# Reworked start phase: pivoted single-pass layer norm, inputs in a short-lived pool, and deeper, finer-grained prefetch of the modulation weights

A Trainium2 kernel in Tile, reviewed for correctness before it was run.

## The reference

~~~python
import math
import jax, jax.numpy as jnp
from jax import lax
import numpy as np
D_MODEL = 2048
BATCH = 1
SEQ = 256
DEPTH = 1
DEC_BATCH = 8
DEC_SEQ = 4
PAST_LEN = 2048
PAGE_SIZE = 128
A_WIDTH = D_MODEL // 2
N_HEADS_A = 4
DV_A = A_WIDTH // N_HEADS_A
DK_A = DV_A // 2
B_WIDTH = D_MODEL - A_WIDTH
DK_B = 128
N_HEADS_B = B_WIDTH // DK_B
DV_B = B_WIDTH // N_HEADS_B
D_FF = 5504
CONV_W = 3
CHUNK = 64
EPS = 1e-5
ALPHA = (2 * DEPTH) ** 0.25
BETA = (8 * DEPTH) ** -0.25
PROJ_SIZES = (N_HEADS_A * DK_A, N_HEADS_A * DK_A, A_WIDTH, N_HEADS_A, N_HEADS_A, A_WIDTH,
              N_HEADS_B * DK_B, N_HEADS_B * DK_B, B_WIDTH, B_WIDTH)
D_IN = sum(PROJ_SIZES)
kernel_name = 'hymba_mlstm_hgrn2_convffn_deepnorm_adaln_step'
def _split(z, sizes):
    out = []
    start = 0
    for s in sizes:
        out.append(z[..., start:start + s])
        start += s
    return out
def layer_norm(x, g=None, b=None):
    xf = x.astype(jnp.float32)
    mu = jnp.mean(xf, axis=-1, keepdims=True)
    var = jnp.mean(jnp.square(xf - mu), axis=-1, keepdims=True)
    y = (xf - mu) * lax.rsqrt(var + EPS)
    if g is not None:
        y = y * g.astype(jnp.float32) + b.astype(jnp.float32)
    return y.astype(x.dtype)
def _head_rms(h, g):
    hn = h * lax.rsqrt(jnp.mean(jnp.square(h), axis=-1, keepdims=True) + EPS)
    return hn.reshape(h.shape[0], h.shape[1], -1) * g.astype(jnp.float32)
def _to_chunks(t, L):
    B, T, H, d = t.shape
    return t.reshape(B, T // L, L, H, d).transpose(1, 0, 3, 2, 4)
def _from_chunks(t):
    NC, B, H, L, d = t.shape
    return t.transpose(1, 0, 3, 2, 4).reshape(B, NC * L, H, d)
def _mlstm_chunk(carry, xs):
    C, n, m = carry
    q, k, v, logi, logf = xs
    L = q.shape[2]
    b = jnp.cumsum(logf, axis=-1)
    causal = jnp.tril(jnp.ones((L, L), dtype=bool))
    D = jnp.where(causal, b[..., :, None] - b[..., None, :] + logi[..., None, :], -jnp.inf)
    inter = b + m[..., None]
    m_t = jnp.maximum(inter, jnp.max(D, axis=-1))
    w_inter = jnp.exp(inter - m_t)
    S = jnp.einsum('bhtd,bhsd->bhts', q, k) * jnp.exp(D - m_t[..., None])
    num = w_inter[..., None] * jnp.einsum('bhtd,bhde->bhte', q, C) + jnp.einsum('bhts,bhse->bhte', S, v)
    den = w_inter * jnp.einsum('bhtd,bhd->bht', q, n) + jnp.sum(S, axis=-1)
    h = num / jnp.maximum(jnp.abs(den), jnp.exp(-m_t))[..., None]
    dec_end = b[..., -1:] - b + logi
    inter_end = b[..., -1] + m
    m_new = jnp.maximum(inter_end, jnp.max(dec_end, axis=-1))
    wk = jnp.exp(dec_end - m_new[..., None])
    sc = jnp.exp(inter_end - m_new)
    C_new = sc[..., None, None] * C + jnp.einsum('bhs,bhsd,bhse->bhde', wk, k, v)
    n_new = sc[..., None] * n + jnp.einsum('bhs,bhsd->bhd', wk, k)
    return (C_new, n_new, m_new), h
def _hgrn2_chunk(S, xs):
    q, k, logf, v = xs
    L = q.shape[2]
    b = jnp.cumsum(logf, axis=2)
    causal = jnp.tril(jnp.ones((L, L), dtype=bool))
    dec = jnp.where(causal[:, :, None], b[:, :, :, None, :] - b[:, :, None, :, :], -jnp.inf)
    A = jnp.einsum('bhtd,bhtsd,bhsd->bhts', q, jnp.exp(dec), k)
    o = jnp.einsum('bhtd,bhde->bhte', q * jnp.exp(b), S) + jnp.einsum('bhts,bhse->bhte', A, v)
    wk = k * jnp.exp(b[:, :, -1:] - b)
    S_new = jnp.exp(b[:, :, -1])[..., None] * S + jnp.einsum('bhsd,bhse->bhde', wk, v)
    return S_new, o
def _layer(x, c, C0, n0, m0, S0, buf0, lb, w_ada, b_ada, w_in, b_gate_a, norm_a, norm_b,
           w_out, ln1_g, ln1_b, w_up, conv_w, conv_b, w_down, ln2_g, ln2_b):
    B, T, _ = x.shape
    L = math.gcd(T, CHUNK)
    f32 = jnp.float32
    mod = jax.nn.silu(c) @ w_ada + b_ada
    sh1, sc1, g1, sh2, sc2, g2 = jnp.split(mod[:, None, :], 6, axis=-1)
    h = layer_norm(x) * (1 + sc1) + sh1
    z = (h @ w_in).astype(f32)
    qa, ka, va, ia, fa, oa, fb, qb, vb, gb = _split(z, PROJ_SIZES)
    qa = qa.reshape(B, T, N_HEADS_A, DK_A) * DK_A ** -0.5
    ka = ka.reshape(B, T, N_HEADS_A, DK_A)
    va = va.reshape(B, T, N_HEADS_A, DV_A)
    logi = ia + b_gate_a[0].astype(f32)
    logf = jax.nn.log_sigmoid(fa + b_gate_a[1].astype(f32))
    xs_a = (_to_chunks(qa, L), _to_chunks(ka, L), _to_chunks(va, L),
            _to_chunks(logi[..., None], L)[..., 0], _to_chunks(logf[..., None], L)[..., 0])
    (C1, n1, m1), ha = lax.scan(_mlstm_chunk, (C0.astype(f32), n0.astype(f32), m0.astype(f32)), xs_a)
    ya = _head_rms(_from_chunks(ha), norm_a) * jax.nn.sigmoid(oa)
    lbh = lb.astype(f32).reshape(N_HEADS_B, DK_B)
    fb = fb.reshape(B, T, N_HEADS_B, DK_B)
    logfb = jnp.log(lbh + (1 - lbh) * jax.nn.sigmoid(fb))
    kb = (1 - lbh) * jax.nn.sigmoid(-fb)
    qb = qb.reshape(B, T, N_HEADS_B, DK_B)
    vb = vb.reshape(B, T, N_HEADS_B, DV_B)
    xs_b = (_to_chunks(qb, L), _to_chunks(kb, L), _to_chunks(logfb, L), _to_chunks(vb, L))
    S1, hb = lax.scan(_hgrn2_chunk, S0.astype(f32), xs_b)
    yb = _head_rms(_from_chunks(hb), norm_b) * jax.nn.silu(gb)
    mix = jnp.concatenate([ya, yb], axis=-1).astype(x.dtype) @ w_out
    x1 = layer_norm(ALPHA * x + g1 * mix, ln1_g, ln1_b)
    h2 = layer_norm(x1) * (1 + sc2) + sh2
    a, u = jnp.split(h2 @ w_up, 2, axis=-1)
    ext = jnp.concatenate([buf0.astype(a.dtype), a], axis=1)
    conv = conv_b
    for j in range(CONV_W):
        conv = conv + conv_w[j] * ext[:, j:j + T]
    ff = (jax.nn.gelu(conv, approximate=False) * u) @ w_down
    x2 = layer_norm(ALPHA * x1 + g2 * ff, ln2_g, ln2_b)
    dt = x.dtype
    return x2, (C1.astype(dt), n1.astype(dt), m1.astype(dt), S1.astype(dt), ext[:, T:].astype(dt))
def setup_inputs(seed: int = 0) -> dict:
    key = jax.random.key(seed)
    ks = jax.random.split(key, 26)
    nrm = jax.random.normal
    f32 = jnp.float32
    d_inv = D_MODEL ** -0.5
    inp = {}
    inp['x_prompt'] = nrm(ks[0], (BATCH, SEQ, D_MODEL), f32)
    inp['x_sample'] = nrm(ks[1], (DEC_BATCH, DEC_SEQ, D_MODEL), f32)
    inp['state_mlstm_C'] = 0.5 * nrm(ks[2], (DEPTH, DEC_BATCH, N_HEADS_A, DK_A, DV_A), f32)
    inp['state_mlstm_n'] = nrm(ks[3], (DEPTH, DEC_BATCH, N_HEADS_A, DK_A), f32)
    inp['state_mlstm_m'] = 0.5 * nrm(ks[4], (DEPTH, DEC_BATCH, N_HEADS_A), f32)
    inp['state_hgrn_S'] = 0.5 * nrm(ks[5], (DEPTH, DEC_BATCH, N_HEADS_B, DK_B, DV_B), f32)
    inp['cache_ffn_conv'] = 0.7 * nrm(ks[6], (DEPTH, DEC_BATCH, CONV_W - 1, D_FF), f32)
    inp['c_prompt'] = nrm(ks[7], (BATCH, D_MODEL), f32)
    inp['c_sample'] = nrm(ks[8], (DEC_BATCH, D_MODEL), f32)
    inp['hgrn_lb_logits'] = 0.5 * nrm(ks[9], (DEPTH + 1, N_HEADS_B * DK_B), f32)
    inp['w_ada'] = 0.5 * d_inv * nrm(ks[10], (DEPTH, D_MODEL, 6 * D_MODEL), f32)
    inp['b_ada'] = 0.02 * nrm(ks[11], (DEPTH, 6 * D_MODEL), f32)
    inp['w_in'] = d_inv * nrm(ks[12], (DEPTH, D_MODEL, D_IN), f32)
    i_bias = 0.1 * nrm(ks[13], (DEPTH, 1, N_HEADS_A), f32)
    f_bias = 3.0 + 3.0 * jax.random.uniform(ks[14], (DEPTH, 1, N_HEADS_A), f32)
    inp['b_gate_a'] = jnp.concatenate([i_bias, f_bias], axis=1)
    inp['norm_a'] = 1.0 + 0.02 * nrm(ks[15], (DEPTH, A_WIDTH), f32)
    inp['norm_b'] = 1.0 + 0.02 * nrm(ks[16], (DEPTH, B_WIDTH), f32)
    inp['w_out'] = BETA * d_inv * nrm(ks[17], (DEPTH, D_MODEL, D_MODEL), f32)
    inp['ln1_g'] = 1.0 + 0.02 * nrm(ks[18], (DEPTH, D_MODEL), f32)
    inp['ln1_b'] = 0.02 * nrm(ks[19], (DEPTH, D_MODEL), f32)
    inp['w_up'] = BETA * d_inv * nrm(ks[20], (DEPTH, D_MODEL, 2 * D_FF), f32)
    inp['conv_w'] = CONV_W ** -0.5 * nrm(ks[21], (DEPTH, CONV_W, D_FF), f32)
    inp['conv_b'] = 0.02 * nrm(ks[22], (DEPTH, D_FF), f32)
    inp['w_down'] = BETA * D_FF ** -0.5 * nrm(ks[23], (DEPTH, D_FF, D_MODEL), f32)
    inp['ln2_g'] = 1.0 + 0.02 * nrm(ks[24], (DEPTH, D_MODEL), f32)
    inp['ln2_b'] = 0.02 * nrm(ks[25], (DEPTH, D_MODEL), f32)
    return inp
def reference(x_prompt, x_sample, state_mlstm_C, state_mlstm_n, state_mlstm_m, state_hgrn_S,
              cache_ffn_conv, c_prompt, c_sample, hgrn_lb_logits, w_ada, b_ada, w_in, b_gate_a,
              norm_a, norm_b, w_out, ln1_g, ln1_b, w_up, conv_w, conv_b, w_down, ln2_g, ln2_b):
    lb_all = jnp.cumsum(jax.nn.softmax(hgrn_lb_logits.astype(jnp.float32), axis=0), axis=0)
    Bp = x_prompt.shape[0]
    dt = x_prompt.dtype
    yp, ys = x_prompt, x_sample
    sp_list, ss_list = [], []
    for l in range(DEPTH):
        params = (lb_all[l], w_ada[l], b_ada[l], w_in[l], b_gate_a[l], norm_a[l], norm_b[l], w_out[l],
                  ln1_g[l], ln1_b[l], w_up[l], conv_w[l], conv_b[l], w_down[l], ln2_g[l], ln2_b[l])
        yp, sp = _layer(yp, c_prompt,
                        jnp.zeros((Bp, N_HEADS_A, DK_A, DV_A), dt), jnp.zeros((Bp, N_HEADS_A, DK_A), dt),
                        jnp.zeros((Bp, N_HEADS_A), dt), jnp.zeros((Bp, N_HEADS_B, DK_B, DV_B), dt),
                        jnp.zeros((Bp, CONV_W - 1, D_FF), dt), *params)
        ys, ss = _layer(ys, c_sample, state_mlstm_C[l], state_mlstm_n[l], state_mlstm_m[l],
                        state_hgrn_S[l], cache_ffn_conv[l], *params)
        sp_list.append(sp)
        ss_list.append(ss)
    C_p = jnp.stack([s[0] for s in sp_list])
    n_p = jnp.stack([s[1] for s in sp_list])
    m_p = jnp.stack([s[2] for s in sp_list])
    S_p = jnp.stack([s[3] for s in sp_list])
    conv_p = jnp.stack([s[4] for s in sp_list])
    C_s = jnp.stack([s[0] for s in ss_list])
    n_s = jnp.stack([s[1] for s in ss_list])
    m_s = jnp.stack([s[2] for s in ss_list])
    S_s = jnp.stack([s[3] for s in ss_list])
    conv_s = jnp.stack([s[4] for s in ss_list])
    return (yp, ys, C_p, n_p, m_p, S_p, conv_p, C_s, n_s, m_s, S_s, conv_s)
_first_inputs = setup_inputs
def setup_inputs(seed=0):
    import zlib
    import numpy as np
    out = dict(_first_inputs(seed))
    spreads = {}
    factors = {'cache_ffn_conv': 22.88,
     'norm_a': 200.0,
     'norm_b': 192.402,
     'ln1_g': 22.686,
     'ln1_b': 23.423,
     'conv_b': 200.0,
     'ln2_g': 22.24,
     'ln2_b': 21.746,
     'conv_w': 2.729}
    for name, (base, spread) in spreads.items():
        noise = np.random.default_rng([zlib.crc32(name.encode()), seed]).standard_normal(out[name].shape)
        drawn = base * np.exp(spread * noise) if base else spread * noise
        out[name] = __import__('jax').numpy.asarray(drawn.astype(out[name].dtype))
    for name, factor in factors.items():
        out[name] = (out[name] * factor).astype(out[name].dtype)
    return out
_narrow_inputs = setup_inputs
def setup_inputs(seed=0):
    out = dict(_narrow_inputs(seed))
    wider = {'norm_a': 4.92,
     'norm_b': 4.01,
     'ln1_g': 3.17,
     'ln1_b': 3.17,
     'conv_b': 6.07,
     'ln2_g': 3.14,
     'ln2_b': 3.14}
    for name, times in wider.items():
        mean = out[name].mean()
        out[name] = (mean + times * (out[name] - mean)).astype(out[name].dtype)
    return out
_drawn_inputs = setup_inputs
def setup_inputs(seed=0):
    import zlib
    import numpy as np
    out = dict(_drawn_inputs(seed))
    spreads = {}
    factors = {}
    for name, (base, spread) in spreads.items():
        noise = np.random.default_rng([zlib.crc32(name.encode()), seed]).standard_normal(out[name].shape)
        drawn = base * np.exp(spread * noise) if base else spread * noise
        out[name] = __import__('jax').numpy.asarray(drawn.astype(out[name].dtype))
    for name, factor in factors.items():
        out[name] = (out[name] * factor).astype(out[name].dtype)
    return out
~~~

## The kernel before

This version passed the check below.

Parts that the change does not touch are left out, as marked.

~~~python
from contextlib import ExitStack
import numpy as np
import concourse.bacc as bacc
import concourse.bass as bass
import concourse.tile as tile
from concourse import mybir
from concourse.bass_utils import run_bass_kernel_spmd
F32 = mybir.dt.float32
F32R = mybir.dt.float32r
U8 = mybir.dt.uint8
AF = mybir.ActivationFunctionType
ALU = mybir.AluOpType
PSUM = bass.MemoryType.PSUM
P = 128
D = 2048
KT = 16
TP = 256
NB = 8
TS = 4
T = TP + NB * TS
SP0 = T - P
HA, HB = 4, 8
DVA = 256
DFF = 5504
NF = DFF // P
EPS = 1e-5
ALPHA = 2.0 ** 0.25
BIG = 3.0e38
GK = 8
NT = 73
NL = 3
NH = 4
NR = 7
NQ = 5
NA = 7
BATCH = 4
NS = 4
RATE = 1.3
RA = 2
NPRE = 12
AD0 = 176
UNITS = (2, 2, 0, 4)
FILL = (2, 0, 2, 1, 2)
WIDTH = 3
SPACING = 5
KG = (2, 2, 4, 4, 4)
ADA_K = (2, 2, 2, 2, 4, 4)
NSPLIT = 28
NUP = 3
LEVELS = (1, 2, 4, 8, 16, 32, 64)
CHUNKS = (15, 14, 14)
PK = {}
_o = 0
for _n, _w in (("b_ada", 96), ("norm_a", 8), ("norm_b", 8), ("ln1_g", 16), ("ln1_b", 16), ("ln2_g", 16),
               ("ln2_b", 16), ("conv_w", 3 * NF), ("conv_b", NF), ("lb", 16)):
    PK[_n] = (_o, _o + _w)
    _o += _w
NPK = _o
CC = {}
TW = 96
_o = 0
for _n, _w in (("ident", P), ("i4", 32), ("bm3", NB), ("cap", 416)):
    CC[_n] = (_o, _o + _w)
    _o += _w
NCC = _o
def _constants():
    c = np.zeros((P, NCC), np.float32)
    def put(name, a):
        c[: a.shape[0], CC[name][0]:CC[name][1]] = a
    p = np.arange(P)
    put("ident", np.eye(P, dtype=np.float32))
    t = np.arange(TP)
    tok = SP0 + p
    ts = TP + np.arange(NB * TS)
    same = (tok[:, None] >= TP) & ((tok[:, None] - TP) // TS == (ts[None, :] - TP) // TS)
    ok = np.concatenate([p[:, None] <= t[None, :], p[:, None] <= p[None, :],
                         same & (tok[:, None] <= ts[None, :])], 1)
    put("cap", np.where(ok, BIG, -BIG).astype(np.float32))
    put("bm3", ((p[:, None] % 32) // TS == np.arange(NB)[None, :]).astype(np.float32))
    put("i4", np.tile(np.eye(32, dtype=np.float32), (4, 1)))
    first = np.zeros(T, bool)
    first[TP::TS] = True
    rows = np.zeros((HA, 2, T), np.float32)
    rows[:, 0] = np.where(first, 0.0, 1.0)
    rows[:, 1] = np.where(first, -BIG, 0.0)
    lm = np.zeros((P, len(LEVELS), T // 2), np.float32)
    for i, m in enumerate(LEVELS):
# ... lines 88 to 90 left out
        lm[:, i, :P] = np.tile(pair(p[:, None], r[None, :]), (1, 2))
# ... lines 92 to 95 left out
WIN_ORDER = []
for _g in range(4):
    WIN_ORDER += [("a", _g), ("b", 2 * _g), ("b", 2 * _g + 1)]
Y_ORDER = [k for kind, h in WIN_ORDER for k in ((2 * h, 2 * h + 1) if kind == "a" else (8 + h,))]
O_QA, O_KA, O_VA, O_IA, O_FA, O_OA, O_FB, O_QB, O_VB, O_GB = (
# ... lines 101 to 105 left out
def _ada_units():
    u, k = [], 0
    for n in ADA_K:
        u.append([16 * m + k + q for m in range(2) for q in range(n)])
        k += n
    return u + [[16 * m + 8 * z + q for q in range(8)] for m in range(2, 6) for z in range(2)]
UNITS_ADA = _ada_units()
STEPS_ADA = [(u, g) for u, f in enumerate(UNITS_ADA) for g in range(2 * len(f))]
class K:
    def __init__(self, ctx, tc, i, o):
        self.ctx, self.tc, self.nc, self.i, self.o = ctx, tc, tc.nc, i, o
        self.n = 0
    def nm(self, s):
        self.n += 1
        return f"{s}_{self.n}"
    def tt(self, out, a, b, op, eng=None):
        (eng or self.nc.vector).tensor_tensor(out=out, in0=a, in1=b, op=op)
    def stt(self, out, a, s, b, op0, op1):
        self.nc.vector.scalar_tensor_tensor(out=out, in0=a, scalar=s, in1=b, op0=op0, op1=op1)
    def tsc(self, out, a, s1, s2, op0, op1=None, eng=None):
        kw = {} if op1 is None else {"op1": op1}
        (eng or self.nc.vector).tensor_scalar(out=out, in0=a, scalar1=s1, scalar2=s2, op0=op0, **kw)
    def act(self, out, a, f, **kw):
        self.nc.scalar.activation(out, a, f, **kw)
    def mm(self, out, lhsT, rhs, start, stop, **kw):
        self.nc.tensor.matmul(out, lhsT, rhs, start=start, stop=stop, **kw)
    def ps(self, w, tag="sd"):
        return self.psum.tile([P, w], F32, tag=tag, name=self.nm(tag), bufs={"mm": 2, "ad": 1, "sd": 5}[tag])
    def t288(self, dt=F32):
        return self.misc.tile([P, T], dt, tag="t", name=self.nm("t"), bufs=NT)
    def pk(self, name, j, n=1):
        a = PK[name][0] + j
        return self.pks[:, a:a + n]
    def cst(self, name, rows=P):
        a, b = CC[name]
        return self.cs[:rows, a:b]
    def split(self, src, hi=None, lo=None):
        hi = self.t288(F32R) if hi is None else hi
        lo = self.t288(F32R) if lo is None else lo
        self.nc.scalar.copy(hi, src)
        self.tt(lo, src, hi.bitcast(F32), ALU.subtract)
        return hi, lo
    def queue_weights(self):
# ... lines 149 to 159 left out
        for c, nk in enumerate(CHUNKS):
            for n in range(2 * max(j, NUP), 2 * (j + nk)):
                q += [i["w_up_b"][n - 2 * NUP][:, z * GK:(z + 1) * GK] for z in range(2)]
            j += nk
# ... lines 164 to 167 left out
    def load_to(self, n):
        while len(self.w_raw) < min(n, len(self.wq)):
            src = self.wq[len(self.w_raw)]
            raw = self.wp.tile([P, 1024], F32, tag="raw", name=self.nm("raw"), bufs=NR)
            w = int(np.prod(src.shape[1:]))
            self.nc.sync.dma_start(raw[:, :w], src.rearrange("p a c -> p (a c)") if len(src.shape) == 3
                                   else src.rearrange("p a b c -> p (a b c)"))
            self.w_raw.append((raw, w))
    def high_to(self, n):
        while len(self.w_hi) < min(n, len(self.wq)):
            self.load_to(len(self.w_hi) + 1)
            raw, w = self.w_raw[len(self.w_hi)]
            hi = self.wp.tile([P, 1024], F32R, tag="whi", name=self.nm("whi"), bufs=NH)
            self.nc.scalar.copy(hi[:, :w], raw[:, :w])
            self.w_hi.append(hi)
    def low_to(self, n):
        while len(self.w_lo) < min(n, len(self.wq)):
            self.high_to(len(self.w_lo) + 1)
            (raw, w), hi = self.w_raw[len(self.w_lo)], self.w_hi[len(self.w_lo)]
            lo = self.wp.tile([P, 1024], F32R, tag="raw", name=self.nm("wlo"), bufs=NR)
            self.tt(lo[:, :w], raw[:, :w], hi[:, :w].bitcast(F32), ALU.subtract)
            self.w_lo.append(lo)
    def granule(self):
        n = self.w_used
        self.w_used += 1
        self.low_to(n + NL - 1)
        self.high_to(n + NH - 1)
        self.load_to(n + NQ)
        return self.w_hi[n], self.w_lo[n]
    def products(self, ps, hl, c0, xs, first, last, w=P):
        hi, lo = hl
        for q, (xh, xl) in enumerate(xs):
            c = slice(c0 + q * w, c0 + (q + 1) * w)
            self.mm(ps, hi[:, c], xh, first and q == 0, False)
            self.mm(ps, hi[:, c], xl, False, False)
            self.mm(ps, lo[:, c], xh, False, last and q == len(xs) - 1)
    def project(self, xs):
        ps = self.ps(T, "mm")
        for k in range(0, len(xs), GK):
            part = xs[k:k + GK]
            self.products(ps, self.granule(), 0, part, k == 0, k + GK >= len(xs))
            self.slot()
        return ps
    def tick(self):
        for g in list(self.bg):
            if next(g, self) is self:
                self.bg.remove(g)
    def slot(self):
        self.tick()
        self.credit += self.rate
        self.ada_batch()
        self.since += 1
        for g in list(self.active):
            if next(g, self) is self:
                self.active.remove(g)
    def later(self, *fs):
        def run():
            for f in fs:
                f()
                yield
        self.bg.append(run())
    def settle(self):
        while self.bg:
            self.tick()
    def ada_load(self, n):
        while len(self.ad_raw) < min(n, self.ad_limit):
            s = len(self.ad_raw)
            ahead = 0 <= s - AD0 < NPRE
            if not ahead and s >= (self.ad_n if s < AD0 else max(self.ad_n, AD0 + NPRE)) + NA:
                break
            if ahead:
                raw = self.pre.tile([P, 1024], F32, tag="apre", name=self.nm("apre"), bufs=NPRE)
            else:
                raw = self.wp.tile([P, 1024], F32, tag="araw", name=self.nm("araw"), bufs=NA)
            self.nc.sync.dma_start(raw, self.i["w_ada"][s])
            self.ad_raw.append(raw)
    def ada_batch(self):
        while self.credit >= BATCH:
            self.credit -= BATCH
            for _ in range(BATCH):
                self.ada_step()
    def ada_step(self):
        s = self.ad_n
        if s >= self.ad_stop:
            return
        self.ad_n += 1
        self.ada_load(s + NA)
        raw, (u, g) = self.ad_raw[s], STEPS_ADA[s]
        w = 32 * len(UNITS_ADA[u])
        nk = 256 // w
        if g == 0:
            if self.ad_pend is not None and self.ad_pend[0]:
                next(self.ad_pend[1])
            self.ad_ps = self.ps(w, self.ad_tag if u % 2 else "ad")
        for z in range(nk):
            k = nk * g + z
            for q in range(4):
                c = (4 * z + q) * w
                self.mm(self.ad_ps[32 * q:32 * q + 32], self.csp[:, k, :], raw[:, c:c + w], k == 0, k == KT - 1)
        if k == KT - 1:
            self.ad_pend = [True, None]
            self.ad_pend[1] = self.ada_finish(u, self.ad_ps, self.ad_pend)
            self.bg.append(self.ad_pend[1])
    def ada_finish(self, u, ps, pend):
        f = UNITS_ADA[u]
        n = len(f)
        tr = self.misc.tile([P, 256], F32, tag="adsb", name=self.nm("adsb"), bufs=2)[:, :32 * n]
        self.nc.vector.transpose(out=tr, in_=ps)
        pend[0] = False
        tr = tr.rearrange("p (q r) -> p q r", r=32)[:, :, 0:9]
        while f:
            j, which = f[0], f[0] // KT
            m = sum(1 for x in f if x // KT == which)
            self.stt(self.mod[:, j:j + m, :], tr[:, :m], 1.0 if which in (1, 4) else 0.0,
                     self.pk("b_ada", j, m).unsqueeze(2).to_broadcast([P, m, 9]), ALU.add, ALU.add)
            f, tr = f[m:], tr[:, m:]
            if which == 1:
                for k in range(j - KT, j - KT + m):
                    self.bg.append(self.hidden(k))
        yield
    def mp(self, which, n):
        return self.mod[:, 16 * which + n, 0:1]
    def ms(self, which, n):
# ... lines 291 to 294 left out
    def rstd_of(self, v, pool=False):
# ... lines 296 to 298 left out
        if pool:
            eng = self.nc.gpsimd
            self.tt(q, r, v, ALU.mult, eng=eng)
            self.tt(q, q, r, ALU.mult, eng=eng)
            self.tsc(q, q, -0.5, 1.5, ALU.mult, ALU.add, eng=eng)
            self.tt(r, r, q, ALU.mult, eng=eng)
            return r
        self.tt(q, r, v, ALU.mult)
        self.stt(q, q, -0.5, r, ALU.mult, ALU.mult)
        self.stt(r, q, 1.5, r, ALU.add, ALU.mult)
        return r
    def colsum(self, ps, t, k, n):
        j = 32 * (k % 4)
        self.mm(ps[j:j + 32], self.ones[:, :32], t, k < 4, k >= n - 4)
    def total(self, ps):
        sb = self.t288()
        self.nc.scalar.copy(sb, ps)
        out = self.ps(T)
        self.mm(out, self.ones, sb, True, True)
        return out
    def log1pexp(self, src):
        e = self.t288()
        self.act(e, src, AF.Abs)
        self.act(e, e, AF.Exp, scale=-1.0)
        self.act(e, e, AF.Ln, bias=1.0)
        return e
    def run(self):
        nc, tc, ctx, i = self.nc, self.tc, self.ctx, self.i
        self.misc = ctx.enter_context(tc.tile_pool(name="misc", bufs=1))
        self.wp = ctx.enter_context(tc.tile_pool(name="wp", bufs=1))
        self.psum = ctx.enter_context(tc.tile_pool(name="psum", bufs=1, space=PSUM))
        one = self.misc.tile
        self.cs = one([P, NCC], F32, name="cs")
        self.pks = one([P, NPK], F32, name="pks")
        self.mod = one([P, 96, 9], F32, name="mod")
        self.csp = one([P, KT, 32], F32, name="csp")
        self.lm = one([P, len(LEVELS), T // 2], U8, name="lm")
        self.ones = one([P, P], F32, name="ones")
        nc.gpsimd.memset(self.ones, 1.0)
        self.onesr = one([P, P], F32R, name="onesr")
        nc.gpsimd.tensor_copy(self.onesr, self.ones)
        self.eps = one([P, 1], F32, name="eps")
        nc.gpsimd.memset(self.eps, EPS)
        nc.scalar.preload_act_table_set("natural_log_exp_and_others")
        self.queue_weights()
        self.active, self.bg, self.since, self.credit, self.rate = [], [], 99, 0.0, 0.0
        self.ad_raw, self.ad_n, self.ad_pend, self.h = [], 0, None, []
        self.ad_stop, self.ad_limit, self.ad_tag = AD0 - 4, AD0, "sd"
        self.start()
        self.mixer()
        self.tail()
    def start(self):
        nc, i = self.nc, self.i
        ct = self.t288()[:, :KT * 9].rearrange("p (k c) -> p k c", c=9)
        nc.sync.dma_start(ct, i["ct"])
        xs = self.xs = [self.t288() for _ in range(KT)]
        for k in range(KT):
            nc.sync.dma_start(xs[k], i["xt"][:, k, :])
        self.ada_load(NA)
        a, b = CC["cap"][0], PK["b_ada"][1]
        nc.sync.dma_start(self.cs[:, :a], i["cst"][:, :a])
        nc.sync.dma_start(self.pks[:, :b], i["pk"][:, :b])
        nc.gpsimd.memset(self.csp, 0.0)
        e = self.t288()[:, :KT * 9].rearrange("p (k c) -> p k c", c=9)
        self.act(e, ct, AF.Abs)
        self.act(e, e, AF.Exp, scale=-1.0)
        self.act(e, e, AF.Ln, bias=1.0)
        self.stt(e, ct, 0.0, e, ALU.min, ALU.subtract)
        self.act(e, e, AF.Exp)
        self.tt(self.csp[:, :, 0:9], ct, e, ALU.mult)
        sm = self.ps(T)
        for k in range(KT):
            self.colsum(sm, xs[k], k, KT)
        mu = self.t288()
        self.tsc(mu, self.total(sm), 1.0 / (32 * D), None, ALU.mult)
        self.ada_step()
        self.ada_step()
        sq = self.ps(T)
        for k in range(KT):
            self.tt(xs[k], xs[k], mu, ALU.subtract, eng=nc.gpsimd if k % 3 == 2 else None)
            s = self.t288()
            if k % 4 == 3:
                self.tt(s, xs[k], xs[k], ALU.mult)
            else:
                self.act(s, xs[k], AF.Square)
            self.colsum(sq, s, k, KT)
            if k % 4 == 1:
                self.ada_step()
        var = self.t288()
        self.tsc(var, self.total(sq), 1.0 / (32 * D), EPS, ALU.mult, ALU.add)
        self.rx = self.rstd_of(var)
        self.h = []
        self.z = [self.t288() for _ in range(NSPLIT)]
        self.load_to(2)
        for _ in range(2):
            self.tick()
            self.ada_step()
        k0, done = 0, 0
        for g, ks in enumerate(KG[:-1]):
            while len(self.h) < k0 + ks:
                self.tick()
            nj = GK // ks
            for p in range(NSPLIT // nj):
                hl = self.granule()
                for j in range(nj):
                    ps = self.ps(T, "sd" if j % 2 else "mm")
                    self.products(ps, hl, j * ks * P, self.h[k0:k0 + ks], True, True)
                    self.tick()
                    self.bg.append(self.partial(self.z[nj * p + j], ps, g == 0))
                self.credit += 2 if done < 14 or done % 3 == 0 else 1
                self.ada_batch()
                done += 1
            k0 += ks
        while len(self.h) < KT:
            self.tick()
    def partial(self, a, ps, first):
        if first:
            self.nc.scalar.copy(a, ps)
        else:
            self.tt(a, a, ps, ALU.add)
        yield
    def hidden(self, k):
        x = self.xs[k]
        hf = self.t288()
        self.tt(x, x, self.rx, ALU.mult)
        self.tsc(hf[:, :TP], x[:, :TP], self.mp(1, k), self.mp(0, k), ALU.mult, ALU.add)
        self.tt(self.smp(hf), self.smp(x), self.ms(1, k), ALU.mult)
        self.tt(self.smp(hf), self.smp(hf), self.ms(0, k), ALU.add)
        yield
        self.h.append(self.split(hf))
    def mixer(self):
        nc, i = self.nc, self.i
        self.y = [None] * KT
        with self.tc.tile_pool(name="side", bufs=1) as side:
            self.side = side
            self.qm = []
            for j in range(2):
                t = side.tile([P, NB, 32], F32, name=f"qm{j}")
                nc.gpsimd.memset(t, 0.0)
                self.qm.append(t)
            self.nq = 0
            a, b = CC["cap"][0], PK["b_ada"][1]
            nc.sync.dma_start(self.cs[:, a:], i["cst"][:, a:])
            nc.sync.dma_start(self.pks[:, b:], i["pk"][:, b:])
            lmf = side.tile([P, len(LEVELS), T // 2], F32, tag="km", name="lmf", bufs=1)
            nc.sync.dma_start(lmf, i["lm"].rearrange("p (a b) -> p a b", b=T // 2))
            nc.gpsimd.tensor_copy(self.lm, lmf)
            self.hgrn_lb()
            self.ad_tag = "ad"
            hl = self.granule()
            ps = self.ps(T, "mm")
            self.products(ps[:64], hl, 0, self.h, True, True, w=64)
            g = self.gates(ps)
            self.active.append(g)
            todo = []
            pend = [(kh, len(head_cols(*kh))) for kh in WIN_ORDER]
            have = []
            def ready(t):
                have.append(t)
                kh, n = pend[0]
                if len(have) == n:
                    todo.append((self.mlstm if kh[0] == "a" else self.hgrn, kh[1], list(have)))
                    have.clear()
                    pend.pop(0)
            def feed():
                if todo and g not in self.active and len(self.active) < WIDTH and self.since >= SPACING:
                    f, h, zs = todo.pop(0)
                    self.active.append(f(h, zs))
                    self.since = 0
            for p in range(NSPLIT // 2):
                hl = self.granule()
                for j in range(2):
                    ps = self.ps(T, "mm")
                    self.products(ps, hl, j * 512, self.h[12:], True, True)
                    self.tick()
                    self.later(lambda a=self.z[2 * p + j], ps=ps: (self.tt(a, a, ps, ALU.add), ready(a)))
                feed()
# ... lines 476 to 487 left out
            def residual(n):
                while len(self.r) < min(n, KT):
                    x = self.t288()
                    nc.sync.dma_start(x, i["xt"][:, len(self.r), :])
                    self.r.append(x)
            def first(x, ps, n):
                nc.scalar.mul(x, x, ALPHA)
                self.gated(x, ps, 2, n)
            for n in range(KT):
                residual(n + RA)
                ps = self.project([self.y[k] for k in Y_ORDER[:GK]])
                self.later(lambda x=self.r[n], ps=ps, n=n: first(x, ps, n))
            self.bg.append(self.constants())
            for p in range(KT // 2):
                hl = self.granule()
                for j in range(2):
                    ps = self.ps(T, "mm")
                    self.products(ps, hl, j * 512, [self.y[k] for k in Y_ORDER[8:12]], True, True)
                    self.tick()
                    self.later(lambda n=2 * p + j, ps=ps: self.gated(self.r[n], ps, 2, n))
                self.slot()
# ... lines 509 to 512 left out
    def hgrn_lb(self):
        side = self.side
        self.lb = side.tile([P, HB], F32, name="lb")
        self.lb1 = side.tile([P, HB], F32, name="lb1")
        m = side.tile([P, HB], F32, name="lbm")
        e = side.tile([P, 2 * HB], F32, name="lbe")
        self.tt(m, self.pk("lb", 0, HB), self.pk("lb", HB, HB), ALU.max)
        for q in range(2):
            self.tt(e[:, q * HB:(q + 1) * HB], self.pk("lb", q * HB, HB), m, ALU.subtract)
        self.act(e, e, AF.Exp)
        self.tt(m, e[:, :HB], e[:, HB:], ALU.add)
        self.nc.vector.reciprocal(m, m)
        self.tt(self.lb, e[:, :HB], m, ALU.mult)
        self.tsc(self.lb1, self.lb, -1.0, 1.0, ALU.mult, ALU.add)
    def gates(self, ps):
        nc, i, side = self.nc, self.i, self.side
        H = HA
        row = lambda: self.t288()[:H]
        bg = side.tile([64, 1], F32, name="bg")
        nc.gpsimd.dma_start(bg, i["bg"])
        m0 = side.tile([H, NB], F32, name="m0")
# ... lines 534 to 537 left out
        rp = side.tile([H, T + 72], F32, name="rp")
        em = row()
        self.rows2 = rows2 = side.tile([64, 2 * T + 72], F32R, name="rows2")
        self.selr = side.tile([64, H], F32R, name="selr")
        nc.gpsimd.tensor_copy(self.selr, self.cst("i4", 64)[:, :H])
        self.tsc(rows2, self.cst("cap", 64)[:, 0:1].to_broadcast([64, 2 * T + 72]), 0.0, None, ALU.mult)
        logi, xf, e, u, L = row(), row(), row(), row(), row()
        self.tsc(logi, ps[0:H], bg[0:H], None, ALU.add)
        self.tsc(xf, ps[32:32 + H], bg[32:32 + H], None, ALU.add)
        self.act(e, xf, AF.Abs)
        self.act(e, e, AF.Exp, scale=-1.0)
        yield
        self.tsc(u, e, 1.0, None, ALU.add)
        self.act(L, u, AF.Ln)
        self.stt(e, u, 1.0, e, ALU.subtract, ALU.subtract)
        self.act(u, L, AF.Exp, scale=-1.0)
        yield
        self.tt(e, e, u, ALU.mult)
        self.tt(L, L, e, ALU.subtract)
        self.stt(xf, xf, 0.0, L, ALU.min, ALU.subtract)
        b, g, gm, M = row(), row(), row(), row()
        nc.vector.tensor_tensor_scan(out=b, data0=rmul, data1=xf, initial=0.0, op0=ALU.mult, op1=ALU.add)
        yield
        self.tt(g, logi, b, ALU.subtract)
        nc.vector.tensor_copy(gm, g)
        self.tt(self.smp(gm)[:, :, 0], self.smp(g)[:, :, 0], m0, ALU.max)
        nc.vector.tensor_tensor_scan(out=M, data0=radd, data1=gm, initial=0.0, op0=ALU.add, op1=ALU.max)
        yield
        r4 = rp
        self.tsc(r4[:, :T], M, -1.0, None, ALU.mult)
        bc = lambda ap: ap.unsqueeze(2).to_broadcast([H, NB, TS])
        self.tt(r4[:, T:T + 32].rearrange("p (b t) -> p b t", t=TS), bc(m0), self.smp(M), ALU.subtract)
        self.tt(r4[:, T + 32:T + 40], m0, self.smp(M)[:, :, TS - 1], ALU.subtract)
        self.act(r4[:, T:T + 40], r4[:, T:T + 40], AF.Exp)
        mt = row()
# ... lines 573 to 575 left out
        wk = row()
        self.tsc(wk[:, :TP], g[:, :TP], M[:, TP - 1:TP], None, ALU.subtract)
        self.tt(self.smp(wk), self.smp(g), bc(self.smp(M)[:, :, TS - 1]), ALU.subtract)
        self.act(wk, wk, AF.Exp)
        mo = side.tile([H, 1 + NB], F32, name="mo")
# ... lines 581 to 591 left out
        for c, src in ((slice(0, T + 72), r4), (slice(T + 72, 2 * T + 72), em)):
            nc.scalar.copy(rows2[:H, c], src)
            self.tt(rows2[32:32 + H, c], src, rows2[:H, c].bitcast(F32), ALU.subtract)
        self.gt = side.tile([P, 5, H], F32, name="gt")
        nc.vector.tensor_copy(self.gt, tp.rearrange("p (a b) -> p a b", b=H))
# ... lines 597 to 611 left out
    def copies(self, n):
        t = self.side.tile([P, 4, 32], F32, tag="tri", name=self.nm("tri"), bufs=5)
# ... lines 614 to 619 left out
    def stacked(self, tp, part):
        t = self.side.tile([96, P], F32R, tag="stk", name=self.nm("stk"), bufs=6)
        self.nc.scalar.copy(t, tp[:96])
        r = slice(32 * part, 32 * part + 32)
        self.tt(t[r], tp[r], t[r].bitcast(F32), ALU.subtract)
        return t
    def masked(self, t):
        vm = self.side.tile([96, NB, P], F32R, tag="km", name=self.nm("vm"), bufs=1)
        self.tt(vm, t.bitcast(F32).unsqueeze(1).to_broadcast([96, NB, P]),
                self.cst("bm3", 96).unsqueeze(2).to_broadcast([96, NB, P]), ALU.mult, eng=self.nc.gpsimd)
        return vm
    def outer(self, k3, vm, x):
# ... lines 632 to 640 left out
    def mlstm(self, h, z):
        nc, side = self.nc, self.side
        q, k, v0, v1, o0, o1 = z
        SC = float(P) ** -0.5
        c0 = side.tile([P, NB, DVA + 1], F32, tag="c0", name=self.nm("c0"), bufs=1)
        nc.sync.dma_start(c0, self.i["c0"][h])
        vs = side.tile([P, 3, DVA + 1], F32, tag="vsa", name=self.nm("vs"), bufs=1)
        nc.gpsimd.memset(vs[:, :, DVA:DVA + 1], 1.0)
# ... lines 649 to 660 left out
        dm = side.tile([P, 432], F32, tag="s432", name=self.nm("dm"), bufs=NS)
# ... lines 662 to 666 left out
        sc = side.tile([P, NB], F32, tag="sc", name=self.nm("sc"), bufs=2)
# ... lines 668 to 682 left out
        kw = side.tile([P, 2, P], F32, tag="kw", name=self.nm("kw"), bufs=2)
        for a in range(2):
            self.tsc(kw[:, a, :], kt[:, a * P:(a + 1) * P], self.gt[:, 3 + a, h:h + 1], None, ALU.mult)
        s = dm
        self.stt(s[:, :384], sp[:, :384], SC, dm[:, :384], ALU.mult, ALU.mult)
# ... lines 688 to 706 left out
        def attend(lhs):
# ... lines 708 to 711 left out
            return o
        den = attend(lambda a: self.ones if a < 2 else vs[:, 2, DVA:DVA + 1].to_broadcast([P, P]))
        yield
        co = side.tile([P, DVA + 1], F32, tag="co", name=self.nm("co"), bufs=1)
# ... lines 716 to 718 left out
        self.act(rd, den, AF.Abs)
        self.stt(lse[0], o0, 0.0, lse[0], ALU.min, ALU.subtract)
        self.stt(lse[1], o1, 0.0, lse[1], ALU.min, ALU.subtract)
        for g in lse:
            self.act(g, g, AF.Exp)
# ... lines 724 to 726 left out
        yield
        self.tt(rd, rd, eb, ALU.max)
        nc.vector.reciprocal(rd, rd)
        ce = lambda e: lambda b: c0[:, b, e * P:(e + 1) * P]
# ... lines 731 to 735 left out
        for e in range(2):
            he, sq = self.t288(), self.t288()
            self.tt(he, os[e], rd, ALU.mult)
            self.act(sq, he, AF.Square)
            hs.append(he)
            sqs.append(sq)
        sq = sqs[0]
        self.tt(sq, sq, sqs[1], ALU.add, eng=nc.gpsimd)
        u = self.outer(k3, vm, 1)
        yield
        sq = self.split(sq)
        self.update(ce(0), dc, u, 1)
        vm = self.masked(v3[1])
        ss = self.ps(T)
        self.summed(ss, sq)
        yield
        var = self.t288()
        self.tsc(var, ss, 1.0 / DVA, EPS, ALU.mult, ALU.add)
        rs = self.rstd_of(var, pool=True)
        na = side.tile([P, 2 * NB], F32, tag="na", name=self.nm("na"), bufs=2)
        nc.vector.tensor_reduce(out=na[:, :NB], in_=ks[:, 0, :].rearrange("p (b t) -> p b t", t=TS),
# ... lines 757 to 763 left out
        for e in range(2):
            y = self.t288()
            self.stt(y, hs[e], self.pk("norm_a", 2 * h + e), rs, ALU.mult, ALU.mult)
            self.tt(y, y, lse[e], ALU.mult)
            ys.append(y)
# ... lines 769 to 774 left out
    def hgrn(self, h, z):
# ... lines 776 to 780 left out
        c, k = self.t288(), self.t288()
        self.stt(c, f, 0.0, lse, ALU.min, ALU.subtract)
        self.stt(k, f, 0.0, lse, ALU.max, ALU.add)
        self.act(c, c, AF.Exp)
        self.act(k, k, AF.Exp, scale=-1.0)
# ... lines 786 to 789 left out
        def v4(ap, m):
            w = T if m < TS else TP
            return ap[:, :w].rearrange("p (n z m) -> p n z m", z=2, m=m)
        w1 = side.tile([P, 432], F32, tag="s432", name=self.nm("w1"), bufs=NS)
# ... lines 794 to 796 left out
        two = lambda ap: ap.rearrange("p (y w) -> p y w", y=2)
        xs = {}
        def decays(m):
            x = xs[m] = self.t288()
            c4, x4 = v4(c, m), v4(x, m)
            self.act(x4[:, :, 1, :], c4[:, :, 1, :], AF.Exp)
            if m > 1:
                end = c4[:, :, 0, m - 1:m].to_broadcast(list(c4[:, :, 0, :].shape))
                self.tt(x4[:, :, 0, :], end, c4[:, :, 0, :], ALU.subtract)
                self.act(x4[:, :, 0, :], x4[:, :, 0, :], AF.Exp)
        def weigh(m):
            x4, c4 = v4(xs[m], m), v4(c, m)
            end = c4[:, :, 0, m - 1:m].to_broadcast(list(c4[:, :, 0, :].shape))
            self.tt(c4[:, :, 1, :], c4[:, :, 1, :], end, ALU.add)
            if m == 1:
                x = xs.pop(1)
                self.tt(w2[:, :, P:], odd2(x[:, :TP]), odd2(q[:, :TP]), ALU.mult)
                self.tt(w1[:, 416:], odd(x[:, TP:T]), odd(q[:, TP:T]), ALU.mult)
                return
            self.tt(x4[:, :, 1, :], x4[:, :, 1, :], v4(q, m)[:, :, 1, :], ALU.mult)
            self.tt(x4[:, :, 0, :], x4[:, :, 0, :], v4(k, m)[:, :, 0, :], ALU.mult, eng=nc.gpsimd)
        def keys(m):
            return P if m < 16 else P - m
        def scores(m):
            x = xs.pop(m)
            if m == P:
                p = self.ps(P)
                self.mm(p, x[:, :P], x[:, P:TP], True, True)
                return p
            p = self.ps((T if m < TS else TP) // 2)
            x4, r = v4(x, m), keys(m)
            for y in range(2):
# ... lines 829 to 843 left out
        vs = side.tile([P, 3, P], F32, tag="vs", name=self.nm("vs"), bufs=WIDTH)
# ... lines 845 to 848 left out
        nc.gpsimd.tensor_copy(w1[:, 384:416], q[:, TP:T])
        self.tsc(k, k, self.lb1[:, h:h + 1], None, ALU.mult)
        decays(1)
        yield
        a = side.tile([P, 432], F32, tag="s432", name=self.nm("a"), bufs=NS)
# ... lines 854 to 859 left out
        eb = side.tile([P, 2, NB, TS], F32, tag="eb", name=self.nm("eb"), bufs=WIDTH)
        self.tt(eb[:, 1], self.smp(c)[:, :, TS - 1:TS].to_broadcast([P, NB, TS]), self.smp(c), ALU.subtract)
        self.act(eb[:, 0], self.smp(c), AF.Exp)
        self.act(eb[:, 1], eb[:, 1], AF.Exp)
        s0 = side.tile([P, NB, P], F32, tag="s0", name=self.nm("s0"), bufs=2)
        nc.sync.dma_start(s0, self.i["s0"][h])
        p = self.ps(432)
        for y in range(2):
# ... lines 868 to 922 left out
        nc.gpsimd.dma_start(self.o["ss"][h], s0)
        self.tt(kw, kw, k[:, :TP], ALU.mult, eng=nc.gpsimd)
        lg = self.log1pexp(g)
        p = scores(P)
        yield
        nc.scalar.copy(a[:, T:T + P], p)
        self.stt(lg, g, 0.0, lg, ALU.min, ALU.subtract)
        self.act(lg, lg, AF.Exp)
        kt = self.ps(TP)
# ... lines 932 to 934 left out
        kwt = side.tile([P, 2, P], F32, tag="kw", name=self.nm("kwt"), bufs=2)
        nc.scalar.copy(kwt, kt.rearrange("p (a b) -> p a b", b=P))
        self.tt(lg, lg, g, ALU.mult, eng=nc.gpsimd)
        o = self.ps(T)
        a0 = bass.AP(tensor=a.tensor, offset=a.offset, ap=[a.ap[0], [T, 2], [1, P]])
# ... lines 940 to 942 left out
        yield
        of, sq = self.t288(), self.t288()
        nc.scalar.copy(of, o)
        self.act(sq, of, AF.Square)
        sq = self.split(sq)
        sn = self.ps(P)
        self.mm(sn, kwt[:, 0, :], vs[:, 0, :], True, False)
        self.mm(sn, kwt[:, 1, :], vs[:, 1, :], False, True)
        yield
        so = side.tile([P, P], F32, tag="so", name=self.nm("so"), bufs=1)
        nc.scalar.copy(so, sn)
        nc.gpsimd.dma_start(self.o["sp"][h], so)
        ss = self.ps(T)
        self.summed(ss, sq)
        yield
        var = self.t288()
        self.tsc(var, ss, 1.0 / P, EPS, ALU.mult, ALU.add)
        rs = self.rstd_of(var, pool=True)
        yield
        yield
        y = self.t288()
        self.stt(y, of, self.pk("norm_b", h), rs, ALU.mult, ALU.mult)
        self.tt(y, y, lg, ALU.mult)
        self.y[8 + h] = self.split(y)
# ... lines 967 to 971 left out
    def side_t(self):
        return self.misc.tile([P, NB, TS], F32, tag="gt", name=self.nm("gt"), bufs=3)
    def moments(self, ws, wq, st):
        nc, r = self.nc, self.r
        pv = self.ps(T)
        for n in range(4):
            while st["ready"] <= n:
# ... lines 979 to 1015 left out
    def tiny(self):
        return self.misc.tile([TW, T // TW], F32, tag="tiny", name=self.nm("tiny"), bufs=24)
# ... lines 1018 to 1052 left out
    def constants(self):
        nc, one = self.nc, self.misc.tile
        X = mybir.AxisListType.X
# ... lines 1056 to 1184 left out
    def tail(self):
        nc, i, r = self.nc, self.i, self.r
        with self.tc.tile_pool(name="pre", bufs=1) as self.pre:
# ... lines 1188 to 1206 left out
        with self.tc.tile_pool(name="fin", bufs=1) as fin:
            self.rate = 0.5
            cache = fin.tile([P, NF, NB, 2], F32, name="cache")
            nc.gpsimd.dma_start(cache, i["cache"])
            co = fin.tile([P, NF, 18], F32, name="convo")
            W = TP + 6 * NB
            exts = []
            for j in range(3):
                e = fin.tile([P, W + 2], F32, name=f"ext{j}")
# ... lines 1216 to 1233 left out
            def gate(j, cv, pu, ff, wait=0):
# ... lines 1235 to 1241 left out
                ff[j] = (self.split(f, *(fin.tile([P, T], F32R, tag="ff", name=self.nm("ff"), bufs=31) for _ in range(2))))
            j0 = 0
            for ci, nk in enumerate(CHUNKS):
                ff = [None] * nk
                for j in range(j0, j0 + nk):
                    cv = fin.tile([P, W], F32, tag="cv", name=self.nm("cv"), bufs=3)
# ... lines 1248 to 1380 left out
OUTS = {
# ... lines 1382 to 1384 left out
def build(arr):
    nc = bacc.Bacc("TRN2", target_bir_lowering=False, num_devices=1, dynamic_dma_scratch_size=4096)
    i = {k: nc.dram_tensor(k, v.shape, mybir.dt.from_np(v.dtype), kind="ExternalInput").ap() for k, v in arr.items()}
    o = {k: nc.dram_tensor("o_" + k, s, F32, kind="ExternalOutput").ap() for k, s in OUTS.items()}
# ... lines 1389 to 1411 left out
~~~

## The change

The change shortens the time before the first projection can start. The input tokens arrive in four large DMAs into a temporary pool. Layer-norm statistics are gathered in one pass over the data, shifted by a pivot taken from the first four feature tiles, and the residual mean is removed later, as each hidden tile is built. Space in the same temporary pool gives the modulation weights five more prefetch slots, and the first modulation units shrink to one feature tile each, so that the first hidden tile is ready sooner.

~~~diff
--- before.py
+++ after.py
@@ -32,8 +32,10 @@
 NH = 4
 NR = 7
 NQ = 5
 NA = 7
+NE = 5
+EARLY = 64
 BATCH = 4
 NS = 4
 RATE = 1.3
 RA = 2
@@ -43,9 +45,9 @@
 FILL = (2, 0, 2, 1, 2)
 WIDTH = 3
 SPACING = 5
 KG = (2, 2, 4, 4, 4)
-ADA_K = (2, 2, 2, 2, 4, 4)
+ADA_K = (1, 1, 2, 2, 2, 4, 4)
 NSPLIT = 28
 NUP = 3
 LEVELS = (1, 2, 4, 8, 16, 32, 64)
 CHUNKS = (15, 14, 14)
@@ -232,11 +234,18 @@
     def ada_load(self, n):
         while len(self.ad_raw) < min(n, self.ad_limit):
             s = len(self.ad_raw)
             ahead = 0 <= s - AD0 < NPRE
-            if not ahead and s >= (self.ad_n if s < AD0 else max(self.ad_n, AD0 + NPRE)) + NA:
+            first = s < EARLY and s % 2
+            if s < AD0:
+                mine = sum(1 for z in range(self.ad_n, s) if (z < EARLY and z % 2) == first)
+                if mine >= (NE if first else NA):
+                    break
+            elif not ahead and s >= max(self.ad_n, AD0 + NPRE) + NA:
                 break
-            if ahead:
+            if first:
+                raw = self.early.tile([P, 1024], F32, tag="aearly", name=self.nm("aearly"), bufs=NE)
+            elif ahead:
                 raw = self.pre.tile([P, 1024], F32, tag="apre", name=self.nm("apre"), bufs=NPRE)
             else:
                 raw = self.wp.tile([P, 1024], F32, tag="araw", name=self.nm("araw"), bufs=NA)
             self.nc.sync.dma_start(raw, self.i["w_ada"][s])
@@ -250,9 +259,9 @@
         s = self.ad_n
         if s >= self.ad_stop:
             return
         self.ad_n += 1
-        self.ada_load(s + NA)
+        self.ada_load(s + NA + NE)
         raw, (u, g) = self.ad_raw[s], STEPS_ADA[s]
         w = 32 * len(UNITS_ADA[u])
         nk = 256 // w
         if g == 0:
@@ -343,57 +352,70 @@
         self.queue_weights()
         self.active, self.bg, self.since, self.credit, self.rate = [], [], 99, 0.0, 0.0
         self.ad_raw, self.ad_n, self.ad_pend, self.h = [], 0, None, []
         self.ad_stop, self.ad_limit, self.ad_tag = AD0 - 4, AD0, "sd"
-        self.start()
+        with tc.tile_pool(name="early", bufs=1) as self.early:
+            self.start(self.early)
         self.mixer()
         self.tail()
-    def start(self):
+    def start(self, xin):
         nc, i = self.nc, self.i
         ct = self.t288()[:, :KT * 9].rearrange("p (k c) -> p k c", c=9)
         nc.sync.dma_start(ct, i["ct"])
-        xs = self.xs = [self.t288() for _ in range(KT)]
-        for k in range(KT):
-            nc.sync.dma_start(xs[k], i["xt"][:, k, :])
-        self.ada_load(NA)
+        xt = xin.tile([P, KT, T], F32, name="x")
+        for k in range(0, KT, 4):
+            nc.sync.dma_start(xt[:, k:k + 4, :], i["xt"][:, k:k + 4, :])
+        xs = self.xs = [xt[:, k, :] for k in range(KT)]
         a, b = CC["cap"][0], PK["b_ada"][1]
+        self.ada_load(8)
+        nc.sync.dma_start(self.pks[:, :b], i["pk"][:, :b])
+        self.load_to(3)
         nc.sync.dma_start(self.cs[:, :a], i["cst"][:, :a])
-        nc.sync.dma_start(self.pks[:, :b], i["pk"][:, :b])
         nc.gpsimd.memset(self.csp, 0.0)
         e = self.t288()[:, :KT * 9].rearrange("p (k c) -> p k c", c=9)
         self.act(e, ct, AF.Abs)
         self.act(e, e, AF.Exp, scale=-1.0)
         self.act(e, e, AF.Ln, bias=1.0)
         self.stt(e, ct, 0.0, e, ALU.min, ALU.subtract)
         self.act(e, e, AF.Exp)
         self.tt(self.csp[:, :, 0:9], ct, e, ALU.mult)
-        sm = self.ps(T)
-        for k in range(KT):
-            self.colsum(sm, xs[k], k, KT)
-        mu = self.t288()
-        self.tsc(mu, self.total(sm), 1.0 / (32 * D), None, ALU.mult)
-        self.ada_step()
-        self.ada_step()
-        sq = self.ps(T)
-        for k in range(KT):
-            self.tt(xs[k], xs[k], mu, ALU.subtract, eng=nc.gpsimd if k % 3 == 2 else None)
-            s = self.t288()
-            if k % 4 == 3:
-                self.tt(s, xs[k], xs[k], ALU.mult)
-            else:
+        pv = self.ps(T)
+        for k in range(4):
+            self.colsum(pv, xs[k], k, 4)
+        piv = self.t288()
+        nc.scalar.mul(piv, self.total(pv), 1.0 / (32 * 4 * P))
+        s1, s2 = self.ps(T), self.ps(T)
+        for c in range(0, KT, 4):
+            sq = []
+            for k in range(c, c + 4):
+                self.tt(xs[k], xs[k], piv, ALU.subtract)
+                s = self.t288()
                 self.act(s, xs[k], AF.Square)
-            self.colsum(sq, s, k, KT)
-            if k % 4 == 1:
+                sq.append(s)
+            for k in range(c, c + 4):
+                self.colsum(s1, xs[k], k, KT)
+            for k in range(c, c + 4):
+                self.colsum(s2, sq[k - c], k, KT)
+            if c >= 8:
                 self.ada_step()
         var = self.t288()
-        self.tsc(var, self.total(sq), 1.0 / (32 * D), EPS, ALU.mult, ALU.add)
+        d = self.d = self.t288()
+        self.tsc(d, self.total(s1), 1.0 / (32 * D), None, ALU.mult)
+        self.tt(var, d, d, ALU.mult)
+        self.tsc(var, var, -EPS, None, ALU.add)
+        t2 = self.total(s2)
+        self.stt(var, t2, 1.0 / (32 * D), var, ALU.mult, ALU.subtract)
         self.rx = self.rstd_of(var)
+        for k in range(2):
+            self.tt(xs[k], xs[k], d, ALU.subtract)
         self.h = []
         self.z = [self.t288() for _ in range(NSPLIT)]
-        self.load_to(2)
-        for _ in range(2):
+        for n in range(6):
+            self.ada_step()
             self.tick()
-            self.ada_step()
+            if n == 3:
+                self.tick()
+                self.high_to(1)
         k0, done = 0, 0
         for g, ks in enumerate(KG[:-1]):
             while len(self.h) < k0 + ks:
                 self.tick()
@@ -419,8 +441,10 @@
         yield
     def hidden(self, k):
         x = self.xs[k]
         hf = self.t288()
+        if k >= 2:
+            self.tt(x, x, self.d, ALU.subtract)
         self.tt(x, x, self.rx, ALU.mult)
         self.tsc(hf[:, :TP], x[:, :TP], self.mp(1, k), self.mp(0, k), ALU.mult, ALU.add)
         self.tt(self.smp(hf), self.smp(x), self.ms(1, k), ALU.mult)
         self.tt(self.smp(hf), self.smp(hf), self.ms(0, k), ALU.add)
~~~

## The check

The check is the build for the chip, then a run in the instruction-level simulator with its race detector on. The run must end, and the outputs must be finite and agree with the reference within bounds. The ways it can end:

A. it passes
B. a data race: two accesses to the same memory (SBUF, PSUM or DRAM) that nothing orders, a PSUM bank conflict among them
C. a semaphore race: a wait that different increments can meet, or an increment or clear that is not ordered with a wait and can change what the wait sees
D. deadlock or hang: instructions wait on each other for ever, whether the build finds the cycle, the simulator stops, or the run times out
E. NaN or inf turns up in an output or on the way
F. wrong values: finite, but they differ from the reference by more than the check allows
G. a read of memory that was never written or still holds another tile's data, or an access out of bounds
H. the build refuses the kernel: no space, an operand or instruction that the hardware rules do not allow, or a check of the builder such as low-precision accumulation
I. the chip stops the program with an error

## The review, before the run

**Lifetime of the `early` pool.** It holds `xt` and the odd `w_ada` tiles with `s < EARLY`. `ADA_K` still sums to 16 and a unit with `n` feature tiles has `4n` steps, so the seven shift/scale units take exactly 64 steps. `start` leaves only after `while len(self.h) < KT`, which needs all 64 steps and all 16 `hidden` calls. No `early` tile is touched after the pool closes.

**Progress of the tick loops.** A `while len(self.h) < k0 + ks` loop with no modulation step behind it would spin for ever.
- Before the loop there are 2 steps (`c >= 8`) plus 6, which is 8: units 0 and 1, hence `h[0:2]`.
- After group 0, `ad_n` is 20 and 16 are needed. After group 1 it is 36 and 32 are needed.
- After group 2 it is 52 and 48 are needed. After group 3 it is 72 and 64 are needed.

All are met.

**Small units.** For `n = 1`, `w = 64` and `nk = 4`. Four steps cover 16 k-tiles, and `(4*z+q)*w` fills 1024 columns exactly. `ada_finish` gives `m = 1` for shift and then for scale. The total stays at 192 steps, so `AD0 = 176` still starts the last unit. Host packing is not shown; it already had to serve two unit widths.

**Ring counts in `ada_load`.** `mine` counts from `self.ad_n`, which `ada_step` raises before the load, so the tile about to be consumed is not counted. At step 1, tiles 3, 5, 7 and 9 give `mine = 4`. Tile 11 is requested while tile 1 is unread, which makes six tiles for `NE = 5`. From step 56 on, `araw` can likewise ask for eight of seven. The extra DMA waits for a matmul emitted just after it. That matmul depends on its own earlier DMA, on `csp` and on an earlier unit's PSUM release, never on the waiting DMA. The result is a wait, not a cycle.

**PSUM tags.** The parity of later units flips. Steps 64 to 71 run in `start` with `ad_tag = "sd"` and now belong to unit 7, which is odd. Unit 7 therefore holds one of five `sd` banks into the mixer until step 79; before, this unit was number 6 and used `"ad"`. This is the place that deserves the least trust, because up to three generators share the other four banks. By data, unit 7's release needs only `araw` DMAs, its matmuls and the transpose into `adsb`. None of these depends by data on another `sd` first write, so likely the scheduler can always drain it. Within the statistics, `s1`, `s2` and two `total` outputs make four live `sd` tiles. Banks are still 2 + 1 + 5 = 8.

**Accumulation groups.** `s1` and `s2` are in separate banks. `colsum` puts each k residue in its own quadrant, starts at `k < 4` and stops at `k >= 12`. The Trainium skill's PSUM page states that groups in different quadrants of a bank are independent. `pv` uses `n = 4`, so each quadrant is a complete group. All 128 rows are written before `total` reads them.

**Numerics.** `piv` scales by `1/(32*4*P)`, matching 32 replicas of a 512-feature sum. `d` is the mean of `x - piv`. `tsc(var, var, -EPS, None, ALU.add)` gives d² − EPS, and the `stt` gives E[(x−piv)²] − d² + EPS. With a 512-sample pivot, d is small, so cancellation is harmless. `d` is subtracted once per tile: k = 0, 1 in `start`, the rest under `if k >= 2`.

**Space.** `xt` is 18 KiB and five weight tiles are 20 KiB, 38 KiB in all. The `side` pool that later takes the same region needs about 50 KiB. The 16 old `xs` tiles leave the `t` ring, so its 73 slots are under less pressure.

**Safe on a quick look.** The `xt` slices match `i["xt"]`. `stt(var, t2, ...)` has one PSUM input. `pks` is loaded before `ada_finish`. `load_to(3)` and `high_to(1)` keep tag order. The `s >= AD0` branch is unchanged in meaning.

Chances: A 0.85, B 0.01, C 0.01, D 0.05, E 0.01, F 0.02, G 0.02, H 0.03, I 0.00.

Forecast: A.

## The result

The version passed the check. It also gave the right result on a Trainium2 chip.

## Which parts matter

Each of these was run through the same check:

- the change without its part at lines 236 to 254 (from `if not ahead and s >= (self.ad_n if s < AD0 else max(self.ad_n, AD0 + `) of the kernel before: passed the check
- the change without its part at lines 354 to 360 (from `xs = self.xs = [self.t288() for _ in range(KT)]`) of the kernel before: passed the check

## Why

**The tightest count is the start-up of the hidden tiles.** The line `while len(self.h) < k0 + ks:` only calls `self.tick()`, which issues no modulation step.
- The first group needs `h[0:2]`. These come from units 0 and 1, four steps each, so eight steps.
- The statistics loop gives two (`if c >= 8`) and `for n in range(6)` gives six. That is exactly eight.
- With one step fewer, unit 1 would never finish, and the Python loop would spin while the kernel is built (not run).
- The later groups have margin: 20 steps against 16, 36 against 32, 52 against 48, and 72 against 64.

**The `early` pool closes at the right time.** `xt` is last read in `hidden`, and `while len(self.h) < KT` keeps `start` open until all sixteen calls have been traced. Odd weight tiles stop at `EARLY = 64`, while 72 steps are traced in `start`. With `EARLY = 80`, odd tiles from 73 up would be read from `mixer`, after the pool had closed (not run). In one leave-out run the pool held only the inputs, and in the other only weight tiles. Both passed, so neither use depends on the other.

**The rings may ask for one tile too many, and that only waits.**
- At step 1, `ada_load` requests tile 11 while tiles 1, 3, 5, 7 and 9 hold the five slots.
- In code order the waiter, the DMA into tile 11, comes first. The holder, the matmuls that read tile 1, comes after it in the same `ada_step`.
- Those matmuls need tile 1's own earlier DMA, `csp` and unit 0's PSUM tile. None of these needs the waiting DMA or any DMA queued behind it, so there is no cycle.
- The run without the `ada_load` part restores `s + NA`, which never exceeds the ring. It passes too, so the deeper prefetch is not needed for correctness.

**The pivot cancels.** The normalised value is `x - piv - d`, and `d` is the mean of `x - piv`, so any pivot that is the same for every feature of a token gives the same mean removal. `total` multiplies by an all-ones matrix, so every partition holds the same pivot. The factor that must be exact is `1.0 / (32 * D)` for `d` and for `t2`; the factor of `piv` matters only for rounding.

The sign of EPS is right: `var` becomes d² − EPS, and `ALU.subtract` in the `stt` turns that into E[(x−piv)²] − d² + EPS. For unit-normal `x_prompt` and `x_sample`, d has a spread of about √(1/512 − 1/2048) ≈ 0.04, so the subtraction loses almost no digits.

`d` is taken off once: tiles 0 and 1 in `start`, the others under `if k >= 2`. Without that guard the first two tiles would be shifted twice by about 0.04 (not run; whether the bounds would catch it is not shown).

**PSUM groups.** `s1` and `s2` are separate tiles, each padded to its own bank. `colsum` gives each `k % 4` its own 32-partition quadrant. For `pv`, `n = 4` makes each quadrant's single matmul both first and last, and all 128 rows are written before `total` reads them.

**What stays open.** Both leave-out runs kept the new statistics, the new `ADA_K` and the tag shift that puts unit 7 in an `sd` bank. These passed as part of the whole but were not isolated. How long unit 7 keeps its bank in `mixer` depends partly on lines left out. The runs also show nothing about time saved.

## On a chip

The Trainium skill's PSUM page says that two engines meeting in one PSUM bank and quadrant raise an error and spoil the data. The check's race detector counts such a bank conflict as a data race, and it reported none; a simulator pass alone is still not a run on the chip. The stated Trainium2 run gave the right result, which covers that run; its speed is not shown.

## The review in hindsight

The forecast was right. Two steps decided it: counting modulation steps against the tick-only `while` loops, and showing that `start` cannot leave before every tile of the `early` pool has been used. The ring overshoot was also worked out with tile numbers and correctly closed as a wait. The pass of the whole change agrees with this; the leave-out run that restores the old prefetch has no overshoot, so it does not test the point.

Two points could be sharper. The review lists eight steps for the first group and goes on; it does not say that eight is exactly what is needed, which makes this the count with no margin. It also checks, correctly, that the factor of `piv` matches, but does not say that any common pivot cancels in `x - piv - d`.

The claim that the scheduler "can always drain" unit 7's bank agrees with the pass, but it rests partly on mixer lines that are left out.

## What to carry to other kernels

When work is cut into finer units, recount how many units are traced before each loop that only polls for their results, and note where the margin is zero. When tiles move to a pool that closes early, find the last traced reader of every tile in it and compare that with the line that closes the pool. When a prefetch limit exceeds its ring, place the waiting load and the slot's reader in code order and check that the reader needs neither that load nor anything that waits behind it. For shifted statistics, see which scale factors cancel and which must be exact, and that the correction is applied once per tile.
